# A change to a kernel

A Trainium2 kernel in raw Bass. Each change is traced through the code before it is run; then its result is given, and at the end why.

## The inputs

From the reference program:

~~~python
D_MODEL = 1024
BATCH = 1
SEQ = 512
DEPTH = 1
MIX_WIDTH = D_MODEL
ATT_WIDTH = MIX_WIDTH // 2
GMLP_WIDTH = MIX_WIDTH - ATT_WIDTH
ATT_HEAD_DIM = 64
N_ATT_HEADS = ATT_WIDTH // ATT_HEAD_DIM
N_GMLP_GROUPS = 8
GMLP_GROUP_DIM = GMLP_WIDTH // N_GMLP_GROUPS
CHUNK = 128
Q_BLOCK = 128
D_FF = 2816
CONV_WIDTH = 3
EPS = 1e-6
Q_END = ATT_WIDTH
K_END = 2 * ATT_WIDTH
V_END = 3 * ATT_WIDTH
U_END = V_END + GMLP_WIDTH
G_END = U_END + GMLP_WIDTH
IN_COLS = G_END + N_ATT_HEADS
CHUNK_2 = 64
LEFT_CHUNKS = 8
BAND = (LEFT_CHUNKS + 1) * CHUNK_2
MLA_HEADS = 8
MLA_Q_RANK = 256
MLA_KV_RANK = 128
MLA_NOPE = 64
MLA_ROPE = 32
MLA_QK = MLA_NOPE + MLA_ROPE
MLA_V = 64
ROPE_THETA = 10000.0
CA_HEADS = 8
CA_HEAD_DIM = 64
REL_CLIP = 128
D_MIX = MLA_HEADS * MLA_V + CA_HEADS * CA_HEAD_DIM
D_IN = MLA_Q_RANK + MLA_KV_RANK + MLA_ROPE + 3 * CA_HEADS * CA_HEAD_DIM
N_MOD = 6
NEG_INF = -1e30
_drawn_inputs = setup_inputs
def setup_inputs(seed=0):
    out = dict(first_inputs(seed))
    for name, value in second_inputs(seed + 1).items():
        if name != "x":
            out[name + "_2"] = value
    return out
def setup_inputs(seed=0):
    import zlib
    import numpy as np
    out = dict(_drawn_inputs(seed))
    spreads = {}
    factors = {'norm_mix_g': 3.442,
     'gmlp_norm_g': 8.0,
     'norm_ffn_g': 4.451,
     'conv_b': 8.0,
     'g_attn_norm_2': 6.946,
     'g_q_latent_2': 8.0,
     'g_kv_latent_2': 5.34,
     'g_mla_q_2': 8.0,
     'g_mla_k_2': 8.0,
     'g_ca_q_2': 8.0,
     'g_ca_k_2': 8.0,
     'conv_b_2': 17.98,
     'g_mlp_norm_2': 6.337}
    for name, (base, spread) in spreads.items():
        noise = np.random.default_rng([zlib.crc32(name.encode()), seed]).standard_normal(out[name].shape)
        drawn = base * np.exp(spread * noise) if base else spread * noise
        out[name] = __import__('jax').numpy.asarray(drawn.astype(out[name].dtype))
    for name, factor in factors.items():
        out[name] = (out[name] * factor).astype(out[name].dtype)
    return out
~~~

## The kernel

This version passes the check below. Parts that the changes do not touch are left out, as marked.

~~~python
from contextlib import ExitStack
import numpy as np
import concourse.bass as bass
from concourse import mybir
ALU = mybir.AluOpType
ACT = mybir.ActivationFunctionType
F32 = mybir.dt.float32
F32R = mybir.dt.float32r
BF16 = mybir.dt.bfloat16
I32 = mybir.dt.int32
AX_X = mybir.AxisListType.X
P = 128
D = 1024
T = 512
KD = D // P
TB = T // P
# ... lines 17 to 22 stand in the diff
EPS = 1e-6
MLA_QK = 96
ROPE = 32
ROPE_THETA = 10000.0
REL_CLIP = 128
CHUNK = 2048
# ... lines 29 to 36 left out
SMALL_PAD = 128
# ... lines 38 to 42 left out
BASE1 = {}
BASE2 = {}
at = 0
for name, count in STREAM1:
    BASE1[name] = at
# ... lines 48 to 50 left out
for name, count in STREAM2:
    BASE2[name] = at
    at += count
# ... lines 54 to 60 stand in the diff
n_cols = 0
for name, count in [
    ("mix_g", KD), ("ffn_g", KD), ("final_g", KD), ("attn2_g", KD), ("mlp2_g", KD), ("gmlp_g", 4),
# ... lines 64 to 69 left out
def build(nc, xT, cols_in, stream1, down1, stream2, down2, ada, c_row, w_spatial_T, b_spatial_rows, positions, rel_tiles, outT):
    ctx = ExitStack()
    with ctx:
        def sem(name):
            return ctx.enter_context(nc.semaphore(name))
        def sb(name, shape, dt=F32, scope=ctx):
            return scope.enter_context(nc.sbuf_tensor(name, shape, dt))
        psum = ctx.enter_context(nc.psum_tensor("psum", [P, 8, 512], F32))
        bank = [psum[:, b, :] for b in range(8)]
# ... lines 79 to 86 left out
        ones = sb("ones", [P, P])
        eps_c = sb("eps_c", [P, 1])
# ... lines 89 to 97 left out
        raw = [sb(f"raw{s}", [P, CHUNK]) for s in range(2)]
# ... lines 99 to 101 left out
        scratch = [sb(f"scratch{s}", [P, T]) for s in range(4)]
# ... lines 103 to 105 left out
        q_trig, k_trig, ang, turn = [trig_room[:, T * b:T * b + T] for b in range(4)]
# ... lines 107 to 109 left out
        def col_at(name, a, b):
            c = COLS[name][0]
            return cols[a:b, c:c + 1]
# ... lines 113 to 115 left out
        with ExitStack() as s:
            v1 = sb("v1", [P, TB, 512], F32, s)
            u_sb = sb("u_sb", [P, 4, T], F32, s)
            q1 = sb("q1", [P, PAIRS, T], F32, s)
            k1 = sb("k1", [P, PAIRS, T], F32, s)
# ... lines 121 to 127 left out
            csil = sb("csil", [P, D], F32, s)
# ... lines 129 to 142 left out
        with ExitStack() as s:
            qlh = sb("qlh", [P, 2, T], F32R, s)
            qll = sb("qll", [P, 2, T], F32R, s)
            kvh = sb("kvh", [P, T], F32R, s)
            kvl = sb("kvl", [P, T], F32R, s)
            k_rope = sb("k_rope", [P, T], F32, s)
            v2 = sb("v2", [P, TB, 512], F32, s)
            prob2 = [sb(f"prob2{b}", [P, 2, T], F32, s) for b in range(4)]
            probT2 = [sb(f"probT2{b}", [P, 2, T], F32, s) for b in range(2)]
            neg_max2 = sb("neg_max2", [P, 64], F32, s)
# ... lines 153 to 164 stand in the diff
                rel = sb("rel", [P, HEADS, T], F32, s2)
            with ExitStack() as s2:
                mq = sb("mq", [P, HEADS, T], F32, s2)
                mk = sb("mk", [P, HEADS, T], F32, s2)
# ... lines 169 to 171 left out
        lo_done = sem("lo_done")
# ... lines 173 to 179 left out
        setup1, setup2 = sem("setup1"), sem("setup2")
        c_landed, csil_done, csil_moved = sem("c_landed"), sem("csil_done"), sem("csil_moved")
        class Stage:
            pass
        def sems(stage, *names):
            return [sem(f"{stage}_{x}") for x in names]
# ... lines 186 to 188 left out
            s.sq, s.acc, s.ss, s.rstd, s.tmp, s.hi, s.lo = sems(name, "sq", "acc", "ss", "rstd", "tmp", "hi", "lo")
# ... lines 190 to 192 left out
            s.mm, s.h = sems(name, "mm", "h")
# ... lines 194 to 197 left out
            s.mm, s.base, s.tap, s.conv, s.silu, s.gated, s.hi, s.lo = sems(name, "mm", "base", "tap", "conv", "silu", "gated", "hi", "lo")
# ... lines 199 to 205 left out
        p1.mm, p1.act, p1.dve, p1.u, p1.q = sems("p1", "mm", "act", "dve", "u", "q")
        p2 = Stage()
        p2.mm, p2.dve = sems("p2", "mm", "dve")
        forget = Stage()
        forget.act, forget.dve = sems("forget", "act", "dve")
        decay = Stage()
        decay.hi, decay.dve, decay.head = sems("decay", "hi", "dve", "head")
        gate = Stage()
        gate.sq, gate.sum, gate.rstd, gate.done = sems("gate", "sq", "sum", "rstd", "done")
# ... lines 215 to 221 stand in the diff
        mix.hi, mix.lo = sems("mix", "hi", "lo")
        trig = Stage()
        trig.dve, trig.act, trig.row = sems("trig", "dve", "act", "row")
        weighted_acc = sem("weighted_acc")
        rope = Stage()
# ... lines 227 to 253 stand in the diff
        NEXT_BANK = bank[3]
        TURN_BANKS = psum[:, 4:6, :]
        HEADS_BANKS = bank[6:8]
# ... lines 257 to 262 left out
        def unit(a, step):
            return a * STEPS + step
# ... lines 265 to 276 left out
        c_raw = k1[:, 0:D // T, :].rearrange("p k t -> p (k t)")
# ... lines 278 to 284 left out
        def rstd(j):
# ... lines 286 to 288 left out
        def _(sp):
            def chunk(source, j, n, slot, width, first=False):
                if not first:
                    sp.wait_ge(lo_done, n - 1)
                sp.dma_start(raw[slot][:, 0:width], source[bass.ds(j * P, P), 0:width]).then_inc(landed[slot], 16)
# ... lines 294 to 331 left out
            stream(stream1, 0, BASE1["up"] + 2, KF - 2, ada_up)
            for b in range(2):
                ada_tile(N_ADA - 2 + b, b)
# ... lines 335 to 341 stand in the diff
            for m in range(KD):
                sp.wait_ge(res_down2.h, m + 1)
                sp.dma_start(outT[m * P:(m + 1) * P, :], h[:, m, :]).then_inc(out_done, 16)
            sp.wait_ge(out_done, 16 * KD)
        @block.gpsimd
        def _(pool):
# ... lines 348 to 350 left out
            def lows(a, b, w=CHUNK):
                with pool.Fori(0, (b - a) // 2) as i:
                    for s in range(2):
                        low(i * 2 + (a + s), (a + s) % 2, w)
# ... lines 355 to 363 stand in the diff
                        ins = pool.tensor_tensor(wl[slot][:, part], raw[slot][:, part], wh[slot][:, part].bitcast(F32), ALU.subtract)
                    ins.then_inc(lo_done, 1)
            pool.memset(ones[:, :], 1.0).then_inc(setup1, 1)
            pool.memset(eps_c[:, :], EPS).then_inc(setup1, 1)
# ... lines 368 to 380 left out
            for n in range(2):
                for x in range(4):
                    part = slice(w * x, w * x + w)
# ... lines 384 to 387 left out
                    ins = pool.tensor_tensor(wl[n][:, part], raw[n][:, part], wh[n][:, part].bitcast(F32), ALU.subtract)
# ... lines 389 to 399 left out
            for x in range(4):
                part = slice(w * x, w * x + w)
                if x == 0:
                    pool.wait_ge(hi_done, n + 1)
                ins = pool.tensor_tensor(wl[n % 2][:, part], raw[n % 2][:, part], wh[n % 2][:, part].bitcast(F32), ALU.subtract)
# ... lines 405 to 415 left out
            def constant(ins):
                nonlocal made
                made += 1
                ins.then_inc(setup2, 1)
# ... lines 420 to 427 stand in the diff
                constant(pool.affine_select(out=t[:, :], in_=t[:, :], compare_op=ALU.not_equal, fill=1.0, base=0,
                                   pattern=[[-1, P]], channel_multiplier=1))
            constant(pool.memset(ones64[0:64, 0:64], 1.0))
            constant(pool.memset(ones64[64:P, 64:P], 1.0))
# ... lines 432 to 439 left out
        def _(act):
            def high(n, slot, i16=None):
# ... lines 442 to 445 left out
                else:
                    act.wait_ge(landed[slot], i16 + 16 * (n // 2 + 1))
                    act.activation(wh[slot][:, 0:w], raw[slot][:, 0:w], ACT.Copy).then_inc(hi_done, 1)
            def split_next(n, used, value, i=None, per=2):
                if n + 2 >= N_CHUNKS:
                    return
# ... lines 452 to 458 stand in the diff
                ins = act.activation(wh[m % 2][:, w * x:w * x + w], raw[m % 2][:, w * x:w * x + w], ACT.Copy)
                if x == 3:
                    ins.then_inc(hi_done, 1)
# ... lines 462 to 467 left out
            def rsqrt(out, mean_of, width, eps, done, count, times=1):
                act.activation(out, mean_of, ACT.Ln, bias=eps[:, :], scale=float(times * times) / width).then_inc(done, 1)
                act.wait_ge(done, count + 1)
                act.activation(out, out, ACT.Exp, scale=-0.5).then_inc(done, 1)
# ... lines 472 to 489 left out
            def attend(a, prob, probT, neg_max, row_sum, col0, beside=None, before=None):
                def turned(step):
                    V, w = unit(a, step - TURN_LAG), width(step - TURN_LAG)
                    act.wait_ge(att.pt, V + 1)
                    if V >= 2:
                        act.wait_ge(att.pv, V - 1)
                    act.activation(probT[V % 2][:, :, 0:w], TURN_BANKS[:, :, 0:w], ACT.Copy).then_inc(att.ptc, 1)
                for step in range(STEPS + LAG):
                    turning = TURN_LAG <= step < STEPS + TURN_LAG
                    if before is not None:
                        before(step)
                    if turning and a:
                        turned(step)
                    if step < STEPS:
                        V, w = unit(a, step), width(step)
                        if V >= 4:
                            act.wait_ge(att.pt, V - 3)
                        for e in range(2):
                            c = col0 + 2 * step + e
# ... lines 509 to 514 stand in the diff
                        beside(step)
                    if turning and a == 0:
                        turned(step)
                    if step > TB + LAG - 1 and (step - LAG) % TB == 0:
                        heads_high(a, (step - LAG) // TB - 1)
                heads_high(a, PAIRS - 1)
# ... lines 521 to 552 left out
            def up(L, base):
                act.preload_act_table(ACT.Silu)
                def four_tiles(i, base, i_landed=None, first=False):
                    def start(r):
                        act.wait_ge(L.mm, i * 4 + (r + 1))
                        act.activation(scratch[r][:, :], bank[r][:, :], ACT.Identity, bias=col(L.b, i * 4 + r),
                                       scale=col(L.w, i * 12 + (3 * r + 2))).then_inc(L.base, 1)
# ... lines 560 to 702 left out
            def head_square(out, tile, mm):
                act.wait_ge(p2.mm, mm)
                act.activation(out, tile, ACT.Square).then_inc(head.sq, 1)
            def head_root(job, width, ss_bank, times=1):
                act.wait_ge(head.ss, job + 1)
                if job >= 4:
                    act.wait_ge(head.done, job - 3)
                r = scratch[job % 4]
                act.activation(r[:, :], ss_bank[:, :], ACT.Ln, bias=(eps_c if times == 1 else eps64_c)[:, :],
                               scale=float(times * times) / width).then_inc(head.root, 1)
                act.wait_ge(head.root, job + 1)
# ... lines 714 to 722 stand in the diff
            head_root(JOB_KV, P, bank[4])
            head_root(JOB_QL, 2 * P, bank[5])
            act.wait_ge(head.pre, 1)
            act.activation(kvh[:, :], scratch[0][:, :], ACT.Copy).then_inc(lat.hi, 1)
# ... lines 727 to 730 left out
            for p in range(PAIRS + 1):
                if p < PAIRS:
                    for which in range(2):
# ... lines 734 to 736 left out
                        head_square(sq2[which][:, :], bank[c_bank(p) + which][:, :], P2["qk"[which]][p])
                    split_next(base + 2 + p, p2.mm, P2["k"][p])
                if p:
                    for which in range(2):
# ... lines 741 to 767 stand in the diff
            residual_down(res_down2, None, BASE2["down"])
        @block.vector
        def _(dve):
            def ada_sum(a):
                dve.wait_ge(ada_landed[a % 2], 16 * (a // 2 + 1))
                if a == ADA_EARLY:
                    dve.wait_ge(csil_moved, 2)
                for e in range(2):
                    c = csil[:, T * e:T * e + T] if a < ADA_EARLY else CSIL_HALVES[e][:, :]
                    part = ada_raw[:, a % 2, T * e:T * e + T]
                    dve.tensor_tensor_reduce(part, part, c, 1.0, 0.0, ALU.mult, ALU.add, mod_sum[:, e, a:a + 1]).then_inc(ada_red, 1)
# ... lines 779 to 892 left out
                        four_tiles(i, ())
            def heads_low(a, p):
# ... lines 895 to 901 stand in the diff
                            before(step)
                        V, w, c = unit(a, step), width(step), col0 + 2 * step
                        if a == 0:
                            for e in range(2):
                                dve.wait_ge(att.qk, 2 * V + e + 1)
                                dve.tensor_reduce(neg_max[:, c + e:c + e + 1], scores_banks(a, V)[e][:, 0:w], AX_X, ALU.max, negate=True).then_inc(att.max, 1)
                        elif a == 1:
                            dve.wait_ge(att.pt, V - 3)
                            for e in range(2):
                                dve.wait_ge(att.qk, 2 * V + e + 1)
                                dve.tensor_tensor_reduce(prob[V % 4][:, e, 0:w], scores_banks(a, V)[e][:, 0:w], rel[:, 2 * (step // TB) + e, T - w:T],
                                                         -1.0, FAR, ALU.add, ALU.min, neg_max[:, c + e:c + e + 1]).then_inc(att.max, 1)
# ... lines 914 to 920 stand in the diff
                        v = step - NORM_LAG
                        V, w, c = unit(a, v), width(v), col0 + 2 * v
                        dve.wait_ge(att.exp, 2 * V + 2)
                        dve.reciprocal(row_sum[:, c:c + 2], row_sum[:, c:c + 2]).then_inc(att.rinv, 1)
                        dve.wait_ge(att.rinv, V + 1)
                        dve.tensor_scalar(prob[V % 4][:, 0, 0:w], prob[V % 4][:, 0, 0:w], row_sum[:, c:c + 1], None, ALU.mult).then_inc(att.norm, 1)
# ... lines 927 to 932 stand in the diff
                    dve.wait_ge(mix.hi, e0 + e + 1)
                    dve.tensor_tensor(xl[:, tile0 + e, :], source(e)[:, :], xh[:, tile0 + e, :].bitcast(F32), ALU.subtract).then_inc(mix.lo, 1)
# ... lines 935 to 978 left out
            dve.wait_ge(gate.rstd, 2)
            for t in range(TB):
                groups = vg[:, t, :].rearrange("p (g d) -> p g d", g=HEADS)
# ... lines 982 to 992 stand in the diff
                dve.tensor_scalar(v1[:, t, :], bank[t][:, :], mix_col[:, t:t + 1], None, ALU.mult).then_inc(p1.dve, 1)
            dve.wait_ge(small_landed, 32)
            for t in range(4):
# ... lines 996 to 999 left out
                dve.tensor_tensor(scratch[t][:, :], scratch[t][:, :], u_sb[:, t, :], ALU.mult).then_inc(mixing.done, 1)
            def queries(p):
                dve.wait_ge(p1.mm, P1["q"][p])
                dve.scalar_tensor_tensor(q1[:, p, :], (bank[0] if p == 0 else NEXT_BANK)[:, :], HD ** -0.5, mix_row[:, :], ALU.mult, ALU.mult).then_inc(p1.q, 1)
# ... lines 1004 to 1016 stand in the diff
                    queries(p)
                if p < PAIRS and step % TB == 3:
                    keys(p)
            def beside(step):
# ... lines 1021 to 1073 left out
            dve.wait_ge(trig.row, 2)
            dve.wait_ge(rope.sq, 2)
            dve.tensor_tensor(k_rope[64:P, :], bank[1][64:P, :], k_trig[64:P, :], ALU.mult).then_inc(rope.dve, 1)
# ... lines 1077 to 1082 stand in the diff
            r = head_rstd(JOB_KV)
            dve.scalar_tensor_tensor(r[:, :], bank[0][:, :], col("kvl_g"), r[:, :], ALU.mult, ALU.mult).then_inc(head.pre, 1)
            r = head_rstd(JOB_QL)
# ... lines 1086 to 1095 left out
            for p in range(PAIRS):
                for which, (out, g) in enumerate(((cq, "cq_g"), (ck, "ck_g"))):
                    r = head_rstd(job_c(p, which))
                    dve.scalar_tensor_tensor(out[:, p, :], bank[c_bank(p) + which][:, :], col(g), r[:, :], ALU.mult, ALU.mult).then_inc(head.done, 1)
# ... lines 1100 to 1128 stand in the diff
            up(up2, False)
            residual_down(res_down2, 5)
        @block.tensor
        def _(pe):
            def split_product(out, lhs, rhs, first, last):
                for n, (a, b) in enumerate(((0, 0), (0, 1), (1, 0))):
                    ins = pe.matmul(out, lhs[a], rhs[b], start=first and n == 0, stop=last and n == 2)
                return ins
            def weights(slot, a, b):
                return wh[slot][:, a:b], wl[slot][:, a:b]
# ... lines 1139 to 1171 left out
            def attend(a, ready, scores, bias, v, prob, probT, ident, beside=None):
# ... lines 1173 to 1220 left out
            def out_begins(base, a, step):
                if step < STEPS:
                    return
                if step == STEPS:
                    pe.wait_ge(lo_done, base + 1)
                    if a == 0:
                        pe.wait_ge(mix.lo, 4)
                    else:
                        pe.wait_ge(heads.lo, PAIRS * a)
                    pe.wait_ge(att.exp, 2 * unit(a, STEPS - 1))
                first_out(base, a, PAIRS + step - STEPS)
# ... lines 1232 to 1410 left out
            def beside(step):
# ... lines 1412 to 1420 left out
            def head_sum(job, out, ones_of, squares):
                pe.wait_ge(head.sq, N_SQ[job])
                for n, sq in enumerate(squares):
                    ins = pe.matmul(out[:, :], ones_of[:, :], sq[:, :], start=n == 0, stop=n == len(squares) - 1)
                ins.then_inc(head.ss, 1)
            def last_sums():
                norm_sum(norm_attn2, 1, weighted_acc, KD + 2)
                pe.wait_ge(norm_final.acc, KD + 2)
                pe.matmul(SS_FINAL[:, :], ones[:, :], ss_final[:, :], start=True, stop=True).then_inc(norm_final.ss, 1)
            pe.wait_ge(lo_done, base + 1)
            normed_pair(bank[0:2], base % 2, p2.mm, norm_attn2, last_sums)
# ... lines 1432 to 1438 stand in the diff
                        pe.wait_ge(lat.lo, 3)
                    else:
                        pe.wait_ge(head.root, job_c(p - 1, which) + 1)
# ... lines 1442 to 1467 left out
            def chunked_ready(step):
                if step == 0:
                    pe.wait_ge(head.root, job_c(PAIRS - 1, 1) + 1)
                if step == 1:
                    pe.wait_ge(head.done, 2 * PAIRS)
                    pe.wait_ge(p2.dve, TB)
# ... lines 1474 to 1527 stand in the diff
def pair_chunks(w):
    n = w.shape[1] // PAIR_COLS
    return w.reshape(KD, P, n, PAIR_COLS).transpose(2, 1, 0, 3).reshape(n * P, CHUNK)
# ... lines 1531 to 1537 left out
def pad_columns(w, n):
    return np.concatenate([w, np.zeros((w.shape[0], n - w.shape[1]), w.dtype)], 1)
# ... lines 1540 to 1542 left out
def kernel(**inputs):
# ... lines 1544 to 1551 left out
    qk = np.concatenate([np.concatenate([w[:, P * p:P * p + P], w[:, 512 + P * p:512 + P * p + P]], 1) for p in range(PAIRS)], 1)
# ... lines 1553 to 1557 left out
    kvr = np.concatenate([w[:, 256:384], x, x, xs, xs], 1)
    ca = w[:, 416:]
    cqk = np.concatenate([np.concatenate([ca[:, P * p:P * p + P], ca[:, 512 + P * p:512 + P * p + P]], 1) for p in range(PAIRS)], 1)
# ... lines 1561 to 1568 stand in the diff
    parts = {}
    def features(name, a):
        parts[name] = a.reshape(-1, P).T
# ... lines 1572 to 1600 left out
    sign = np.concatenate([-np.ones(half, f32), np.ones(half, f32)])
    scale = f32(MLA_QK ** -0.5)
# ... lines 1603 to 1629 left out
~~~

## The check

Each version is built for the chip and then run in the instruction-level simulator with its race detector on. The run must end, and the outputs must be finite and agree with the reference within bounds. A version can fail by a data race, a semaphore race, a deadlock, NaN or inf, wrong values, a read of memory that it has not written, or a refusal by the build. The simulator fills memory that was never written with NaN and refuses most reads of bytes that still belong to an earlier tile.

## Change 1, to the kernel above

~~~diff
--- before.py
+++ after.py
@@ -17,6 +17,7 @@
 HEADS = 8
 HD = 64
 PAIRS = HEADS // 2
+STEPS = PAIRS * TB
 FF = 2816
 KF = FF // P
 UP_TILES = 2 * KF
@@ -54,7 +55,7 @@
 BASE2["down"] = at
 N_CHUNKS = at + N_DOWN
 def chunk_width(n):
-    if n == BASE1["f"]:
+    if n in (BASE1["f"], BASE2["mkv"]):
         return CHUNK // 2
     return DOWN_CHUNK if n >= BASE2["down"] or BASE1["down"] <= n < BASE1["down"] + N_DOWN else CHUNK
 COLS = {}
@@ -153,12 +154,15 @@
             row_sum2 = sb("row_sum2", [P, 64], F32, s)
             ident2 = sb("ident2", [P, P], F32, s)
             ident_b2 = sb("ident_b2", [P, P], BF16, s)
-            ones96 = sb("ones96", [P, P], F32, s)
+            ones_r = sb("ones_r", [P, P], F32R, s)
             ones64 = sb("ones64", [P, P], F32, s)
             chunk_b = sb("chunk_b", [P, P], BF16, s)
-            sb("to_row2", [P, SMALL_PAD + 2 * P], F32, s)
+            rq = sb("rq", [P, 2 * STEPS], F32, s)
+            sb("to_row2", [P, SMALL_PAD + 2 * P - 2 * STEPS], F32, s)
             sq2 = [sb(f"sq2{b}", [P, T], F32, s) for b in range(2)]
             sqk = [sb(f"sqk{b}", [P, T], F32, s) for b in range(2)]
+            rope_sq = sb("rope_sq", [P, T], F32R, s)
+            v3 = sb("v3", [P, TB, 512], F32, s)
             with ExitStack() as s2:
                 cq = sb("cq", [P, PAIRS, T], F32, s2)
                 ck = sb("ck", [P, PAIRS, T], F32, s2)
@@ -215,7 +219,8 @@
         mixing = Stage()
         mixing.mm, mixing.bias, mixing.done = sems("mixing", "mm", "bias", "done")
         att = Stage()
-        att.qk, att.max, att.exp, att.rinv, att.norm, att.pt, att.ptc, att.pv = sems("att", "qk", "max", "exp", "rinv", "norm", "pt", "ptc", "pv")
+        att.qk, att.raw, att.max, att.exp, att.rinv, att.norm, att.pt, att.ptc, att.pv = sems(
+            "att", "qk", "raw", "max", "exp", "rinv", "norm", "pt", "ptc", "pv")
         heads = Stage()
         heads.hi, heads.lo = sems("heads", "hi", "lo")
         mix = Stage()
@@ -227,27 +232,31 @@
         rope.dve, rope.sq = sems("rope", "dve", "sq")
         head = Stage()
         head.sq, head.ss, head.root, head.rstd, head.pre, head.done = sems("head", "sq", "ss", "root", "rstd", "pre", "done")
+        mla = Stage()
+        mla.mm, mla.sqq, mla.sqk, mla.ssq, mla.ssk, mla.root, mla.rstd, mla.rq, mla.q, mla.k, mla.v = sems(
+            "mla", "mm", "sqq", "sqk", "ssq", "ssk", "root", "rstd", "rq", "q", "k", "v")
         lat = Stage()
         lat.hi, lat.lo = sems("lat", "hi", "lo")
         P1 = {"u": [1, 2, 8, 9], "vg0": 3, "vg": [4, 5, 6, 7], "f": 10, "v0": 11, "v": [12, 13, 14, 15],
               "q": [16, 18, 20, 22], "k": [17, 19, 21, 23]}
-        P2 = {"kv": 1, "rope": 2, "ql": [3, 4], "q": [5, 7, 9, 11], "k": [6, 8, 10, 12], "v0": 13, "v": [14, 15, 16, 17],
-              "mq": [18 + 2 * x for x in range(HEADS)], "mk": [19 + 2 * x for x in range(HEADS)], "mv": [34, 35, 36, 37]}
+        P2 = {"kv": 1, "rope": 2, "ql": [3, 4], "q": [5, 7, 9, 11], "k": [6, 8, 10, 12], "v0": 13, "v": [14, 15, 16, 17]}
+        MLA = {name: n + 1 for n, name in enumerate(
+            ("k0", "q0", "q1", "k1", "q2", "q3", "k2", "q4", "q5", "v0", "k3", "v1", "v2", "v3", "q6", "q7"))}
+        MLA_BANKS = {"k0": bank[2], "q0": bank[3], "q1": bank[0], "k1": bank[1], "q2": bank[4], "q3": bank[5], "k2": bank[3], "q4": bank[0],
+                     "q5": bank[4], "v0": bank[2], "k3": bank[5], "v1": bank[1], "v2": bank[0], "v3": bank[4], "q6": bank[6], "q7": bank[4]}
         V2_BANKS = bank[4:6] + bank[0:2]
-        MV_BANKS = bank[4:6] + bank[2:4]
         JOB_KV, JOB_QL = 0, 1
         def job_c(p, which):
             return 2 + 2 * p + which
-        def job_m(hd, which):
-            return 2 + 2 * PAIRS + 2 * hd + which
         N_SQ = {}
-        for x in range(2 + 2 * PAIRS + 2 * HEADS):
+        for x in range(2 + 2 * PAIRS):
             N_SQ[x] = x + 1 + (x >= JOB_QL)
         def c_bank(p):
             return (6, 4, 0)[p % 3]
-        def m_bank(hd):
-            return (2, 0, 4)[hd % 3]
-        STEPS = PAIRS * TB
+        KEY_SUMS = bank[6]
+        QUERY_SUMS = bank[7]
+        square_q = sq2 + scratch[2:4]
+        EARLY = HEADS // 2
         NORM_LAG = 1
         TURN_LAG = 3
         LAG = 4
@@ -335,7 +344,7 @@
             stream(down1, BASE1["down"], 0, N_DOWN)
             base = N1 + N_DOWN
             for j in range(BASE2["out"] - base):
-                chunk(stream2, j, base + j, (base + j) % 2, CHUNK)
+                chunk(stream2, j, base + j, (base + j) % 2, chunk_width(base + j))
             stream(stream2, base, BASE2["out"] - base, KD // 2)
             stream(stream2, base, BASE2["up"] - base, KF)
             stream(down2, BASE2["down"], 0, N_DOWN)
@@ -355,9 +364,8 @@
                 if (b - a) % 2:
                     low(b - 1, (b - 1) % 2, w)
             def low_quarters(a, b):
-                w = CHUNK // 4
                 for n in range(a, b):
-                    slot = n % 2
+                    slot, w = n % 2, chunk_width(n) // 4
                     pool.wait_ge(hi_done, n + 1)
                     for x in range(4):
                         part = slice(w * x, w * x + w)
@@ -420,8 +428,7 @@
                 pool.wait_ge(setup2, made)
             constant(pool.memset(ident2[:, :], 0.0))
             constant(pool.memset(ident_b2[:, :], 0.0))
-            constant(pool.memset(ones96[0:96, :], 1.0))
-            constant(pool.memset(ones96[96:P, :], 0.0))
+            constant(pool.tensor_copy(ones_r[:, :], ones[:, :]))
             constant(pool.memset(ones64[:, :], 0.0))
             constant(pool.memset(chunk_b[:, :], 0.0))
             for t in (ident2, ident_b2):
@@ -452,7 +459,7 @@
                 act.wait_ge(used, value)
                 high(n + 2, n % 2, None if i is None else i * (16 * per // 2))
             def split_quarter(n, x, used, value):
-                m, w = n + 2, CHUNK // 4
+                m, w = n + 2, chunk_width(n + 2) // 4
                 if x == 0:
                     act.wait_ge(used, value)
                     act.wait_ge(landed[m % 2], 16 * (m // 2 + 1))
@@ -509,6 +516,8 @@
                             act.wait_ge(att.max, 2 * V + e + 1)
                             out = prob[V % 4][:, e, 0:w]
                             source, sign = (out, -1.0) if a == 1 else (scores_banks(a, V)[e][:, 0:w], 1.0)
+                            if a == 2:
+                                sign = rq[:, 2 * step + e:2 * step + e + 1]
                             act.activation(out, source, ACT.Exp, bias=neg_max[:, c:c + 1],
                                            scale=sign, accum_out=row_sum[:, c:c + 1]).then_inc(att.exp, 1)
                     if beside is not None:
@@ -714,9 +723,10 @@
                 act.activation(r[:, :], r[:, :], ACT.Exp, scale=-0.5).then_inc(head.rstd, 1)
             split_next(base, p2.mm, P2["rope"])
             head_square(sq2[0][:, :], bank[0][:, :], P2["kv"])
-            for b in range(2):
-                act.activation(sqk[b][64:P, :], bank[1][64:P, :], ACT.Square).then_inc(rope.sq, 1)
+            act.activation(sqk[0][64:96, :], bank[1][64:96, :], ACT.Square).then_inc(rope.sq, 1)
             split_next(base + 1, p2.mm, P2["ql"][1])
+            act.wait_ge(rope.sq, 1)
+            act.activation(rope_sq[64:96, :], sqk[0][64:96, :], ACT.Copy).then_inc(rope.sq, 1)
             head_square(sq2[1][:, :], bank[2][:, :], P2["ql"][0])
             act.wait_ge(norm_attn2.lo, 2 * KD)
             head_square(scratch[3][:, :], bank[3][:, :], P2["ql"][1])
@@ -741,27 +751,65 @@
                         x = job_c(p - 1, which)
                         head_root(x, HD, SS_BANKS[which], 1 if which else 8)
             split_next(base + 6, p2.mm, P2["v0"])
-            def next_chunk(step):
+            def square_head(hd):
+                act.wait_ge(mla.mm, MLA[f"q{hd}"])
+                if hd >= 4:
+                    act.wait_ge(mla.ssq, hd - 3)
+                act.activation(square_q[hd % 4][0:96, :], MLA_BANKS[f"q{hd}"][0:96, :], ACT.Square).then_inc(mla.sqq, 1)
+            def square_keys(p):
+                act.wait_ge(mla.mm, MLA[f"k{p}"])
+                if p >= 2:
+                    act.wait_ge(mla.ssk, p - 1)
+                act.activation(sqk[p % 2][:, :], MLA_BANKS[f"k{p}"][:, :], ACT.Square).then_inc(mla.sqk, 1)
+            def root_keys(p):
+                act.wait_ge(mla.ssk, p + 1)
+                if p >= 2:
+                    act.wait_ge(mla.k, p - 1)
+                r = scratch[p % 2]
+                act.activation(r[:, :], KEY_SUMS[:, :], ACT.Ln, bias=eps_c[:, :], scale=1.0 / MLA_QK).then_inc(mla.root, 1)
+                act.wait_ge(mla.root, p + 1)
+                act.activation(r[:, :], r[:, :], ACT.Exp, scale=-0.5).then_inc(mla.rstd, 1)
+            def root_heads(hd0, hd1):
+                part = slice(TB * hd0, TB * hd1)
+                act.wait_ge(mla.ssq, hd1)
+                rsqrt(rq[:, part], QUERY_SUMS[:, part], MLA_QK, eps_c, mla.rq, 0 if hd0 == 0 else 2)
+            def values(t):
+                act.wait_ge(mla.mm, MLA[f"v{t}"])
+                act.activation(v3[:, t, :], MLA_BANKS[f"v{t}"][:, :], ACT.Copy).then_inc(mla.v, 1)
+            def chunk_and_squares(step):
                 if 2 <= step < 6:
                     split_quarter(base + 7, step - 2, p2.mm, P2["v"][TB - 1])
-            attend(1, prob2, probT2, neg_max2, row_sum2, 0, next_chunk)
-            for hd in range(HEADS + 1):
-                if hd < HEADS:
-                    for which in range(2):
-                        x = job_m(hd, which)
-                        act.wait_ge(head.ss, x - 3 if hd else x - which)
-                        if which == 0:
-                            head_square(sq2[hd % 2][:, :], bank[m_bank(hd)][:, :], P2["mq"][hd])
-                        else:
-                            head_square(sqk[hd % 2][0:64, :], bank[m_bank(hd) + 1][0:64, :], P2["mk"][hd])
-                if hd:
-                    for which in range(2):
-                        head_root(job_m(hd - 1, which), MLA_QK, bank[6 + which])
-            def next_chunks(step):
-                if 2 <= step < 10:
-                    n, x = (step - 2) // 4, (step - 2) % 4
-                    split_quarter(base + 8 + n, x, p2.mm, (P2["mq"][HEADS - 1], P2["mv"][TB - 1])[n])
-            attend(2, prob2, probT2, neg_max2, row_sum2, 2 * STEPS, next_chunks)
+                if step == STEPS + 1:
+                    square_keys(0)
+                    square_head(0)
+                if step == STEPS + 2:
+                    square_head(1)
+                    square_keys(1)
+            attend(1, prob2, probT2, neg_max2, row_sum2, 0, chunk_and_squares)
+            square_head(2)
+            root_keys(0)
+            square_head(3)
+            square_keys(2)
+            square_head(4)
+            root_keys(1)
+            square_head(5)
+            root_heads(0, EARLY)
+            values(0)
+            square_keys(3)
+            root_keys(2)
+            values(1)
+            root_keys(3)
+            values(2)
+            values(3)
+            def heads_and_chunks(step):
+                if step < 2:
+                    square_head(6 + step)
+                if step == 3:
+                    root_heads(EARLY, HEADS)
+                if 4 <= step < 12:
+                    n, x = (step - 4) // 4, (step - 4) % 4
+                    split_quarter(base + 8 + n, x, mla.mm, (MLA["q7"], MLA["v3"])[n])
+            attend(2, prob2, probT2, neg_max2, row_sum2, 2 * STEPS, heads_and_chunks)
             residual_out(res_out2, norm_mlp2, BASE2["out"])
             norm_high(norm_mlp2, eps_c, 3, after_out(res_out2, norm_mlp2, BASE2["out"]))
             up(up2, BASE2["up"])
@@ -895,7 +943,7 @@
                 high, low = head_tiles(a, p)
                 dve.wait_ge(heads.hi, PAIRS * a + p + 1)
                 dve.tensor_tensor(low, HEADS_BANKS[p % 2][:, :], high.bitcast(F32), ALU.subtract).then_inc(heads.lo, 1)
-            def attend(a, prob, neg_max, row_sum, col0, before=None, beside=None):
+            def attend(a, prob, neg_max, row_sum, col0, before=None, beside=None, after=None):
                 for step in range(STEPS + LAG):
                     if step < STEPS:
                         if before is not None:
@@ -914,7 +962,9 @@
                         else:
                             b = (2, 0)[V % 2]
                             dve.wait_ge(att.qk, 2 * V + 2)
-                            dve.tensor_reduce(neg_max[:, c:c + 2], psum[:, b:b + 2, 0:w], AX_X, ALU.max, negate=True).then_inc(att.max, 2)
+                            dve.tensor_reduce(neg_max[:, c:c + 2], psum[:, b:b + 2, 0:w], AX_X, ALU.max, negate=True).then_inc(att.raw, 1)
+                            dve.wait_ge(att.raw, step + 1)
+                            dve.tensor_tensor(neg_max[:, c:c + 2], neg_max[:, c:c + 2], rq[:, 2 * step:2 * step + 2], ALU.mult).then_inc(att.max, 2)
                         if beside is not None:
                             beside(step)
                     if NORM_LAG <= step < STEPS + NORM_LAG:
@@ -927,6 +977,8 @@
                         dve.tensor_scalar(prob[V % 4][:, 1, 0:w], prob[V % 4][:, 1, 0:w], row_sum[:, c + 1:c + 2], None, ALU.mult).then_inc(att.norm, 1)
                     if step > TB + LAG and (step - LAG - 1) % TB == 0:
                         heads_low(a, (step - LAG - 1) // TB - 1)
+                    if after is not None and step >= STEPS:
+                        after(step)
                 heads_low(a, PAIRS - 1)
             def mix_low(e0, count, tile0, source):
                 for e in range(count):
@@ -982,11 +1034,6 @@
                 dve.tensor_tensor(groups, groups,
                                   vrs[:, HEADS * t:HEADS * t + HEADS].rearrange("p (g c) -> p g c", c=1).broadcast_to([P, HEADS, HD]),
                                   ALU.mult).then_inc(gate.done, 1)
-            dve.wait_ge(csil_done, 3)
-            dve.tensor_tensor(csil[:, :], csil[:, :], c_raw, ALU.mult).then_inc(csil_done, 1)
-            dve.wait_ge(csil_done, 4)
-            ada_sum(0)
-            ada_sum(1)
             dve.wait_ge(norm_mix.rstd, 4)
             for t in range(TB):
                 dve.wait_ge(p1.mm, P1["v"][t])
@@ -1004,13 +1051,18 @@
             def keys(p):
                 dve.wait_ge(p1.mm, P1["k"][p])
                 dve.tensor_tensor(k1[:, p, :], (bank[1] if p == 0 else NEXT_BANK)[:, :], mix_row[:, :], ALU.mult).then_inc(p1.dve, 1)
-            queries(0)
-            keys(0)
             def decay_head(hd):
                 if hd < HEADS:
                     dve.tensor_scalar(dec_k[hd % 4][:, :], dec_all[:, :], col("head_row", hd), None, ALU.mult).then_inc(decay.head, 1)
+            queries(0)
             decay_head(0)
             decay_head(1)
+            dve.wait_ge(csil_done, 3)
+            dve.tensor_tensor(csil[:, :], csil[:, :], c_raw, ALU.mult).then_inc(csil_done, 1)
+            dve.wait_ge(csil_done, 4)
+            ada_sum(0)
+            ada_sum(1)
+            keys(0)
             def next_keys(step):
                 p = step // TB + 1
                 if p < PAIRS and step % TB == 1:
@@ -1077,6 +1129,9 @@
             dve.tensor_tensor(turn[64:P, :], bank[1][0:64, :], k_trig[0:64, :], ALU.mult).then_inc(rope.dve, 1)
             dve.wait_ge(rope.dve, 2)
             dve.tensor_tensor(k_rope[64:P, :], k_rope[64:P, :], turn[64:P, :], ALU.add).then_inc(rope.dve, 1)
+            dve.tensor_tensor(rope_sq[96:P, :], sqk[0][64:96, :], rope_sq[64:96, :].bitcast(F32), ALU.subtract).then_inc(rope.dve, 1)
+            dve.wait_ge(rope.dve, 3)
+            dve.tensor_copy(k_rope[0:64, :], k_rope[64:P, :]).then_inc(rope.dve, 1)
             def head_rstd(job):
                 dve.wait_ge(head.rstd, job + 1)
                 return scratch[job % 4]
@@ -1100,29 +1155,46 @@
             for t in range(TB):
                 dve.wait_ge(p2.mm, P2["v"][t])
                 dve.tensor_copy(v2[:, t, :], V2_BANKS[t][:, :]).then_inc(p2.dve, 1)
-            dve.wait_ge(setup2, 12)
+            dve.wait_ge(setup2, 11)
             dve.wait_ge(rel_landed[0], 32)
             def rest_of_rel(step):
                 if step == TB:
                     dve.wait_ge(rel_landed[1], 32)
-            attend(1, prob2, neg_max2, row_sum2, 0, rest_of_rel)
-            def mla_values(t):
-                dve.wait_ge(p2.mm, P2["mv"][t])
-                dve.tensor_copy(v2[:, t, :], MV_BANKS[t][:, :]).then_inc(p2.dve, 1)
-            for hd in range(HEADS):
-                if hd == HEADS - 1:
-                    for t in range(TB):
-                        mla_values(t)
-                tile = bank[m_bank(hd)]
-                r = head_rstd(job_m(hd, 0))
-                dve.tensor_tensor(mq[:, hd, :], tile[:, :], q_trig, ALU.mult).then_inc(head.pre, 1)
-                dve.wait_ge(head.pre, 4 + 2 * hd)
-                dve.tensor_tensor(mq[:, hd, :], mq[:, hd, :], r[:, :], ALU.mult).then_inc(head.done, 1)
-                tile = bank[m_bank(hd) + 1]
-                r = head_rstd(job_m(hd, 1))
-                dve.scalar_tensor_tensor(mk[0:64, hd, :], tile[0:64, :], col_at("mk_g", 0, 64), r[0:64, :], ALU.mult, ALU.mult).then_inc(head.pre, 1)
-                dve.tensor_tensor(mk[64:P, hd, :], k_rope[64:P, :], r[64:P, :], ALU.mult).then_inc(head.done, 1)
-            attend(2, prob2, neg_max2, row_sum2, 2 * STEPS)
+            def query_head(hd):
+                dve.wait_ge(mla.mm, MLA[f"q{hd}"])
+                dve.tensor_tensor(mq[:, hd, :], MLA_BANKS[f"q{hd}"][:, :], q_trig, ALU.mult).then_inc(mla.q, 1)
+            def key_heads(p):
+                dve.wait_ge(mla.rstd, p + 1)
+                r, tile = scratch[p % 2], MLA_BANKS[f"k{p}"]
+                for e in range(2):
+                    a, b = HD * e, HD * e + HD
+                    dve.scalar_tensor_tensor(mk[0:64, 2 * p + e, :], tile[a:b, :], col_at("mk_g", a, b), r[a:b, :], ALU.mult, ALU.mult)
+                for e in range(2):
+                    a, b = HD * e, HD * e + HD
+                    ins = dve.tensor_tensor(mk[64:P, 2 * p + e, :], k_rope[a:b, :], r[a:b, :], ALU.mult)
+                ins.then_inc(mla.k, 1)
+            def first_heads(step):
+                if step in (STEPS + 1, STEPS + 2):
+                    query_head(step - STEPS - 1)
+            attend(1, prob2, neg_max2, row_sum2, 0, rest_of_rel, None, first_heads)
+            query_head(2)
+            query_head(3)
+            key_heads(0)
+            query_head(4)
+            key_heads(1)
+            query_head(5)
+            key_heads(2)
+            def heads_known(step):
+                if step == 0:
+                    dve.wait_ge(mla.rq, 2)
+                if step == 2 * TB:
+                    dve.wait_ge(mla.rq, 4)
+            def last_heads(step):
+                if step == 0:
+                    key_heads(3)
+                if step in (1, 2):
+                    query_head(5 + step)
+            attend(2, prob2, neg_max2, row_sum2, 2 * STEPS, heads_known, last_heads)
             dve.wait_ge(norm_final.tmp, KD)
             residual_out(res_out2, norm_mlp2, 2, False)
             norm_tiles(norm_mlp2, lambda k: modA[:, 1, k:k + 1], lambda k: mod[:, 3, k:k + 1], lambda: piece(res_out2, norm_mlp2, 2, 3))
@@ -1432,7 +1504,7 @@
             pe.wait_ge(lo_done, base + 2)
             for e in range(2):
                 features_tile(bank[2 + e], (base + 1) % 2, e).then_inc(p2.mm, 1)
-            pe.wait_ge(setup2, 11)
+            pe.wait_ge(setup2, 10)
             def pair_sums(p):
                 for which in range(2):
                     if p == 0:
@@ -1474,54 +1546,100 @@
             def chunked(p, i, e, out, w):
                 return pe.matmul(out[:, 0:w], cq[rows(e), p, P * i:P * i + P], ck[rows(e), p, 0:w], start=True, stop=True)
             nq, nk = BASE2["mq"], BASE2["mkv"]
-            def mla_head(hd):
-                if hd == 0:
-                    pe.wait_ge(lo_done, nk + 1)
-                    pe.wait_ge(att.exp, 2 * unit(1, STEPS - 1))
-                if hd == 1:
-                    pe.wait_ge(att.exp, 2 * unit(1, STEPS))
-                if hd >= 3:
-                    pe.wait_ge(head.done, 2 * PAIRS + 2 * (hd - 2))
+            def queries(hd):
                 for k in range(2):
                     a = 1024 * k + P * hd
-                    ins = split_product(bank[m_bank(hd)][:, :], weights(nq % 2, a, a + P), (qlh[:, k, :], qll[:, k, :]), k == 0, k == 1)
-                ins.then_inc(p2.mm, 1)
-                split_product(bank[m_bank(hd) + 1][:, :], weights(nk % 2, P * hd, P * hd + P), (kvh[:, :], kvl[:, :]), True, True).then_inc(p2.mm, 1)
+                    ins = split_product(MLA_BANKS[f"q{hd}"][:, :], weights(nq % 2, a, a + P), (qlh[:, k, :], qll[:, k, :]), k == 0, k == 1)
+                ins.then_inc(mla.mm, 1)
+            def keys(p):
+                split_product(MLA_BANKS[f"k{p}"][:, :], weights(nk % 2, P * p, P * p + P), (kvh[:, :], kvl[:, :]), True, True).then_inc(mla.mm, 1)
+            def values(t):
+                split_product(MLA_BANKS[f"v{t}"][:, :], (kvh[:, P * t:P * t + P], kvl[:, P * t:P * t + P]), weights(nk % 2, 512, 1024),
+                              True, True).then_inc(mla.mm, 1)
+            def query_sums(hd):
+                pe.wait_ge(mla.sqq, hd + 1)
+                for i in range(TB):
+                    c = 2 * (TB * (hd // 2) + i) + hd % 2
+                    ins = pe.matmul(QUERY_SUMS[:, c:c + 1], square_q[hd % 4][0:96, P * i:P * i + P], ones[0:96, 0:1], start=True, stop=True)
+                ins.then_inc(mla.ssq, 1)
+            def key_sums(p):
+                pe.wait_ge(mla.sqk, p + 1)
+                if p:
+                    pe.wait_ge(mla.root, p)
+                pe.matmul(KEY_SUMS[:, :], ones_r[64:P, :], rope_sq[64:P, :], start=True, stop=False)
+                pe.matmul(KEY_SUMS[:, :], ones64[:, :], sqk[p % 2][:, :], start=False, stop=True).then_inc(mla.ssk, 1)
             def first_heads(step):
-                if step in (STEPS + 1, STEPS + 2):
-                    mla_head(step - STEPS - 1)
+                if step == STEPS + 1:
+                    pe.wait_ge(lo_done, nk + 1)
+                    pe.wait_ge(att.max, 2 * unit(1, STEPS - 1))
+                    keys(0)
+                    queries(0)
+                if step == STEPS + 2:
+                    pe.wait_ge(att.max, 2 * unit(1, STEPS))
+                    queries(1)
+                    keys(1)
             attend(1, chunked_ready, chunked, None, v2, prob2, probT2, ident2, first_heads)
-            def mla_values(t):
-                pe.wait_ge(head.done, 2 * PAIRS + 2 * (6 + t // 2))
-                split_product(MV_BANKS[t][:, :], (kvh[:, P * t:P * t + P], kvl[:, P * t:P * t + P]), weights(nk % 2, 1024, 1536),
-                              True, True).then_inc(p2.mm, 1)
-            for hd in range(1, HEADS + 1):
-                if 2 <= hd < HEADS:
-                    mla_head(hd)
-                if hd == HEADS:
-                    mla_values(0)
-                    mla_values(1)
-                for which in range(2):
-                    x = job_m(hd - 1, which)
-                    if hd == 1:
-                        pe.wait_ge(heads.lo, 2 * PAIRS)
-                    if hd >= 2:
-                        pe.wait_ge(head.root, x - 1)
-                    head_sum(x, bank[6 + which], ones96, [(sq2, sqk)[which][(hd - 1) % 2]])
-            mla_values(2)
-            mla_values(3)
+            queries(2)
+            pe.wait_ge(heads.lo, PAIRS + 3)
+            key_sums(0)
+            queries(3)
+            pe.wait_ge(heads.lo, 2 * PAIRS)
+            query_sums(0)
+            pe.wait_ge(mla.q, 1)
+            keys(2)
+            query_sums(1)
+            pe.wait_ge(mla.q, 2)
+            queries(4)
+            key_sums(1)
+            query_sums(2)
+            pe.wait_ge(mla.q, 3)
+            queries(5)
+            query_sums(3)
+            pe.wait_ge(mla.k, 1)
+            values(0)
+            pe.wait_ge(mla.q, 4)
+            keys(3)
+            key_sums(2)
+            pe.wait_ge(mla.k, 2)
+            values(1)
+            pe.wait_ge(mla.rq, 1)
+            query_sums(4)
+            query_sums(5)
+            key_sums(3)
+            pe.wait_ge(mla.q, 5)
+            values(2)
+            pe.wait_ge(mla.q, 6)
+            values(3)
             def latent_ready(step):
                 if step == 0:
-                    pe.wait_ge(p2.dve, 2 * TB)
+                    pe.wait_ge(mla.v, 1)
+                    pe.wait_ge(mla.k, 3)
                 if step == 1:
-                    pe.wait_ge(head.done, 2 * PAIRS + 2 * HEADS)
-                    pe.wait_ge(head.root, job_m(HEADS - 1, 1) + 1)
+                    pe.wait_ge(mla.v, 3)
+                if step % TB == 0 and step >= 2 * TB:
+                    pe.wait_ge(mla.q, 2 * (step // TB) + 2)
+                    pe.wait_ge(mla.k, step // TB + 1)
             def latent(p, i, e, out, w):
                 hd = 2 * p + e
                 pe.matmul(out[:, 0:w], mq[:, hd, P * i:P * i + P], mk[:, hd, 0:w], start=True, stop=False)
             def chunk_mask(p, i, e, out, w):
                 return pe.matmul(out[:, w - P:w], ident_b2[:, :], chunk_b[:, :], start=False, stop=True)
-            attend(2, latent_ready, latent, chunk_mask, v2, prob2, probT2, ident2, lambda step: out_begins(BASE2["out"], 2, step))
+            def last_heads(step):
+                if step == 0:
+                    pe.wait_ge(mla.root, 4)
+                    queries(6)
+                if step == 1:
+                    pe.wait_ge(mla.v, 4)
+                    queries(7)
+                if step in (2, 3):
+                    query_sums(4 + step)
+                if step == TURN_LAG:
+                    pe.wait_ge(mla.q, 8)
+                    pe.wait_ge(mla.k, 4)
+                if step == LAG + TB:
+                    pe.wait_ge(mla.rq, 3)
+                out_begins(BASE2["out"], 2, step)
+            attend(2, latent_ready, latent, chunk_mask, v3, prob2, probT2, ident2, last_heads)
             residual_out(res_out2, norm_mlp2, BASE2["out"], 2)
             up(up2, norm_mlp2, BASE2["up"])
             residual_down(up2, res_down2, BASE2["down"], None)
@@ -1561,8 +1679,7 @@
     wq = f["w_q_up_2"][0].reshape(2 * P, HEADS, MLA_QK)
     wq = np.concatenate([wq, wq[:, :, 80:96], wq[:, :, 64:80]], 2).reshape(2, P, HEADS * P)
     wkv = f["w_kv_up_2"][0].reshape(P, HEADS, P)
-    wk = np.concatenate([wkv[:, :, :HD], np.zeros((P, HEADS, HD), f32)], 2).reshape(P, HEADS * P)
-    mkv = pad_columns(np.concatenate([wk, wkv[:, :, HD:].reshape(P, 512)], 1), CHUNK)
+    mkv = pad_columns(np.concatenate([wkv[:, :, :HD].reshape(P, 512), wkv[:, :, HD:].reshape(P, 512)], 1), CHUNK)
     stream2 = np.concatenate([
         pair_chunks(kvr), pair_chunks(w[:, :256]), pair_chunks(cqk), wide_chunks(ca[:, 1024:]),
         wq.transpose(1, 0, 2).reshape(P, CHUNK), mkv, pair_chunks(f["w_out_2"][0]), up_chunks(f["w_up_2"][0], 0, 1)])
~~~

### Trace

1. The hunks, in order.
- `STEPS` moves up to the constants with the same formula.
- `chunk_width` gives chunk `mkv` 1024 columns.
- SBUF: `ones96` becomes `ones_r` (F32R). `rq`, `rope_sq` and `v3` are added, and `to_row2` shrinks.
- Semaphores: `att.raw` and the `mla` family are added. New tables are `MLA`, `MLA_BANKS`, `KEY_SUMS` (bank 6), `QUERY_SUMS` (bank 7) and `square_q`.
- SP and Pool take widths from `chunk_width`. `setup2` loses one increment.
- ACT: scale `rq` for a == 2, one rope square plus an F32R copy, and new head and key squares, roots and values.
- DVE: the `csil` work moves, the rope low part and the `k_rope` copy are new, the maximum is scaled, and `query_head` and `key_heads` are new.
- PE: a new MLA order, sums and waits.
- Host: `mkv` packs keys by pair and values at 512.

2. Space. `rq` has 2 * 16 = 32 floats, exactly what `to_row2` loses, so `sq2` keeps its offset. `rope_sq` (2 KiB) and `v3` (8 KiB) push `cq`, `ck`, `mq` and `mk` up by 10 KiB. The outer tensors are partly left out, so no total can be formed.

3. Does `setup2` agree? Two `ones96` memsets become one copy, so PE goes from 11 to 10 and DVE from 12 to 11. `ones_r` reads `ones`, which Pool set much earlier. The counts agree.

4. Chunks. `base` holds kvr, base+1 ql, base+2..5 cqk, base+6..7 values, base+8 mq, base+9 mkv. `split_quarter(base + 7, ...)` takes m = base+9, w = 256, columns 0 to 1023. SP loads that width and Pool uses 256 too. Keys read 0..511 and values 512..1023. Chunk base+10 overwrites the mq slot after `mla.mm` 16 (q7), and base+11 the mkv slot after 14 (v3). Both slots are free by then.

5. Rope. ACT squares `bank[1][64:96]` (`rope.sq` 1), waits for 1, and copies to `rope_sq[64:96]` (2). DVE has `dve.wait_ge(rope.sq, 2)` before its reads. Its `rope.dve` runs 1, 2, 3 (add), 4 (low part); `wait_ge(rope.dve, 3)` covers the add before the copy to `k_rope[0:64]`. Inputs of the subtraction both start at partition 64, output at 96. `key_sums` reads 64:128, so high plus low are all written. `ones64` is block diagonal, so rows 0..63 sum the even head and 64..127 the odd one. The arithmetic holds.

6. Do PE's products match `MLA`? Issue order: k0 q0 | q1 k1 | q2 q3 k2 q4 q5 v0 k3 v1 v2 v3 | q6 q7. These are numbers 1 to 16 exactly.

7. Bank reuse.
- At step 17 `att.max` 62 frees banks 2, 3 (step 14, V = 30). At step 18, 64 frees banks 0, 1. For a == 1 the exponential reads `prob`, so the maximum is enough.
- q2 and q3 take banks 4, 5 after the last turned product.
- k2 on bank 3 follows `mla.q` 1 and `mla.sqq` 1; q4 on bank 0 follows q 2, sqq 2; q5 on bank 4 follows q 3, sqq 3.
- v0 on bank 2 follows k 1; k3 on bank 5 q 4; v1 on bank 1 k 2; v2 on bank 0 q 5; v3 on bank 4 q 6.
- q6 on bank 6 follows `mla.root` 4; q7 on bank 4 `mla.v` 4.
- Scores at step 0 (banks 2, 3) wait v 1, k 3; step 1 (banks 0, 1) waits v 3.
Every PE write follows both readers.

8. Banks 6 and 7. `heads.lo` 7 (p = 2) frees bank 6, 8 frees bank 7. `query_sums(4)` waits `mla.rq` 1, the logarithm's read. Pair 0's output at step 4 follows q 8 and sqq 8 at step 3; pair 1's at step 8 follows `mla.rq` 3. This needs PE's `beside` to run before the turn and the output of its step; those lines are left out.

9. `rq` indices. For hd 5, i 2: c = 2 * (8 + 2) + 1 = 21, and step 10, e 1 reads 21. `root_heads(0, 4)` covers 0..15 and `(4, 8)` 16..31. `mla.rq` runs 1, 2, then 3, 4. DVE waits 2 at step 0 and 4 at step 8. ACT's scale operand is its own earlier output, ordered through DVE's `att.max`. `att.raw` reaches step+1 before the in-place multiply. Since `rq` is positive, the scaled maximum is the maximum of the scaled scores.

10. Square and root buffers. hd 4 reuses `sq2[0]` after `mla.ssq` 1, hd 7 `scratch[3]` after 4. `sqk[0]` for p = 2 waits ssk 1. `scratch[0]` for p = 2 waits `mla.k` 1. `mq` overlays `cq` and `ck`, but `query_head(0)` waits for `mla.mm` 2, issued after the last chunked scores. `mk` overlays `rel`, whose last read by DVE gives `att.max` 64; `key_heads(0)` waits for `mla.rstd` 1, which ACT gives after waiting for that.

11. Is there a cycle? ACT's `root_keys(0)` needs ssk 1, which PE gives after q2 and heads.lo 7. PE's `key_sums(1)` needs root 1. `square_keys(2)` needs mm 7, after sqq 1 and q 1. `root_heads(0, 4)` needs ssq 4, reached after q5. `values(1)` needs mm 12, after k 2, where DVE needs rstd 2, already given. `root_keys(3)` needs ssk 4, after root 3. In attention 2, q6 needs root 4, and PE at step 3 needs q 8 from DVE step 2. No circle appears.

12. Can ACT and DVE read one bank together? `square_head(0)` and `query_head(0)` both wait only for `mla.mm` 2 and read bank 3. Nothing orders the two reads; the same holds for all eight heads. The Trainium skill's PSUM page says two engines on one bank and quadrant collide on the chip, reads against reads included. As memory accesses both are reads, so no data ordering is violated; it is open whether this check counts such a pair. This is the real exposure.

13. Key gains. `col_at("mk_g", a, b)` now also reads rows 64..127, used by no earlier printed line. The host line that fills `mk_g` is left out. If its upper half is not a second copy, odd heads get wrong keys. `ins.then_inc(mla.k, 1)` on the last of four DVE operations relies on that queue's FIFO.

14. The `csil` move. `c_raw` is `k1[:, 0:2, :]`. The product is still issued and waited (`csil_done` 4) before `keys(0)` overwrites it. `queries(0)` touches only `q1`.

15. Weighing. Counts, bank handovers and index maps close throughout. The first possible fault is the unordered read pair of step 12 (B), then the unseen `mk_g` rows (F). The riskiest new write is k2 into bank 3 under q0's readers, closed by `pe.wait_ge(mla.q, 1)` with `query_sums(0)`. The likelier forecast is a pass, with the read pair as a serious doubt.

Verdict before the run: it passes the check (chance of passing: 62 in 100).

### Result

The version failed with a data race.

~~~text
PsumBankConflict: PSUM bank conflict (core 0): Activation READ(psum) and the earlier DVE READ(psum) both use PSUM bank 3, partitions 0-31, and nothing orders them: the earlier instruction is DVE instruction #774 and engine Activation is only synchronized with DVE instructions through #769.
Prior Instruction I-3317 : DVE TensorTensor wait:S[mla_mm]>=2 out=[dt.float32@mq_set:[[4096, 128], [1, 512]]] in=[dt.float32@psum_set+1536:[[4096, 128], [1, 512]], dt.float32@ada_raw_set:[[2048, 128], [1, 512]]] op=AluOpType.mult  update:S[mla_q]++1
Current Instruction I-1522 : ACT Activation wait:S[mla_mm]>=2 out=[dt.float32@sq20_set:[[512, 96], [1, 512]]] in=[dt.float32@psum_set+1536:[[4096, 96], [1, 512]], 0, 1, 0] func=ActivationFunctionType.Square  update:S[mla_sqq]++1
  F
~~~

## Trying a fix

Step 12 of the trace found this fault. DVE #774, `query_head(0)`, and the ACT square of `square_head(0)` both wait only for `mla_mm` >= 2 and read bank 3; ACT is synchronized with DVE only through #769. All eight heads share the slip, so `query_head` has to wait for its head's `mla.sqq`.

~~~diff
--- before.py
+++ after.py
@@ -1163,4 +1163,5 @@
             def query_head(hd):
                 dve.wait_ge(mla.mm, MLA[f"q{hd}"])
+                dve.wait_ge(mla.sqq, hd + 1)
                 dve.tensor_tensor(mq[:, hd, :], MLA_BANKS[f"q{hd}"][:, :], q_trig, ALU.mult).then_inc(mla.q, 1)
             def key_heads(p):
~~~

ACT squares heads 0 to 7 in order, so `mla.sqq` hd + 1 means that head's read is over before DVE reads. No square waits for the same head's `mla.q`: q4 needs only q 2, q5 needs q 3, and heads 6 and 7 are squared one step before DVE multiplies them. Thus no cycle appears and no count changes. Key reads are already ordered through `mla.rstd`. What remains is the unseen `mk_g` rows and left-out step order. Chance of passing: 80 in 100.

The patched version passed the check.

The pass confirms that waiting for each head's square orders the reads in every head without closing a cycle; the patched version was not run on a chip. It cures the fault: the PSUM rule demands some order between the two reads of a query bank within a quadrant, and the wait fixes one, with ACT's square first. The retained `mla.mm` wait is redundant, since `mla.sqq` already implies it. The check reported nothing else in the patched version. The change's hunks were not tested one by one.

## Why change 1 failed

The deciding rule is on the Trainium skill's PSUM page: two different engines may not be in one bank and quadrant together, and two reads count like any other pair.

Before the change, DVE called `head_rstd(job_m(hd, 0))` ahead of its multiply. That wait on `head.rstd` lay behind ACT's square, PE's sum and ACT's root. The same page records ScalarE and VectorE reads that overlap as raising `PSUM_COLLISION` and mostly returning wrong data.

The trace in hindsight. Step 12 cited the deciding rule and then turned aside with "As memory accesses both are reads, so no data ordering is violated; it is open whether this check counts such a pair". That let the ordinary rule for memory reads outweigh the PSUM rule, although the page cited in the same step counts reads against reads. Step 15 repeated the error by forecasting a pass over a fault that it had itself placed first.

The printed code offered contrasts. For the rope, `dve.wait_ge(rope.sq, 2)` puts DVE's read of `bank[1]` after ACT's square, and `key_heads` waits for `mla.rstd`, behind `square_keys`. `query_head` lacked such a wait. Step 7's "Every PE write follows both readers" orders PE against the readers, not the readers against each other.

Step 13's worry about the upper rows of `mk_g` was no failure: the patched version reads the same rows and passes.

To carry over. When a change replaces a wait on a late result by a wait on the matmul itself, list every ACT and DVE reader of that PSUM bank and find the semaphore that orders them against each other. Two reads by different engines in one bank and quadrant need that order as much as a read and a write do.
